# A change to a kernel

A Trainium2 kernel in raw Bass. Each change is traced through the code before it is run; then its result is given, and at the end why.

## The inputs

From the reference program:

~~~python
D_MODEL = 1024
BATCH = 1
SEQ = 256
DEPTH = 2
CHUNK = 64
EPS = 1e-6
LRU_WIDTH = D_MODEL
LRU_BLOCKS = 16
LRU_BLOCK_DIM = LRU_WIDTH // LRU_BLOCKS
LRU_CONV = 4
LRU_C = 8.0
RET_QK_DIM = 256
RET_V_DIM = 512
RET_HEADS = D_MODEL // RET_QK_DIM
RET_QK = RET_HEADS * RET_QK_DIM
RET_V = RET_HEADS * RET_V_DIM
ROPE_BASE = 10000.0
SC_WIDTH = D_MODEL
SC_CONV = 3
D_FF = 2816
SPLIT_SIZES = (LRU_WIDTH, LRU_WIDTH, RET_QK, RET_QK, RET_V, RET_V,
               SC_WIDTH, SC_WIDTH, SC_WIDTH, 3 * D_MODEL)
MIX_IN = sum(SPLIT_SIZES)
DEPTH_2 = 1
HEAD_DIM = 64
N_HEADS_A = 8
N_KV_A = 2
GROUP_A = N_HEADS_A // N_KV_A
WINDOW_A = 128
N_HEADS_B = 8
DILATED_PATTERNS = ((128, 1), (512, 4), (2048, 16))
WIDTH_A = N_HEADS_A * HEAD_DIM
WIDTH_B = N_HEADS_B * HEAD_DIM
D_MIX = WIDTH_A + WIDTH_B
KV_WIDTH_A = N_KV_A * HEAD_DIM
D_IN_PROJ = WIDTH_A + 2 * KV_WIDTH_A + 3 * WIDTH_B
N_BIAS_HEADS = N_HEADS_A + N_HEADS_B
NUM_BUCKETS = 32
MAX_DISTANCE = 1024
D_FF_2 = 4 * D_MODEL
def setup_inputs(seed=0):
    out = dict(first_inputs(seed))
    for name, value in second_inputs(seed + 1).items():
        if name != "x":
            out[name + "_2"] = value
    return out
def setup_inputs(seed=0):
    import zlib
    import numpy as np
    out = dict(_drawn_inputs(seed))
    spreads = {}
    factors = {'lru_b_a': 8.0,
     'lru_b_x': 8.0,
     'ffn2_pre_g': 3.499,
     'ffn2_post_g': 4.916,
     'g_pre_mix_2': 3.913,
     'sink_a_2': 8.0,
     'g_out_a_2': 33.301,
     'g_out_b_2': 34.359,
     'g_post_mix_2': 17.157,
     'g_pre_mlp_2': 20.73,
     'g_post_mlp_2': 26.655,
     'b_ple_gate_2': 38.738,
     'g_post_ple_2': 36.418}
    for name, (base, spread) in spreads.items():
        noise = np.random.default_rng([zlib.crc32(name.encode()), seed]).standard_normal(out[name].shape)
        drawn = base * np.exp(spread * noise) if base else spread * noise
        out[name] = __import__('jax').numpy.asarray(drawn.astype(out[name].dtype))
    for name, factor in factors.items():
        out[name] = (out[name] * factor).astype(out[name].dtype)
    return out
~~~

## The kernel

This version passes the check below. Parts that the changes do not touch are left out, as marked.

~~~python
from contextlib import ExitStack
import numpy as np
import concourse.bass as bass
from concourse import mybir
F32 = mybir.dt.float32
F32R = mybir.dt.float32r
I32 = mybir.dt.int32
ALU = mybir.AluOpType
ACT = mybir.ActivationFunctionType
AX_X = mybir.AxisListType.X
ds = bass.ds
P = 128
S = 256
D = 1024
DEPTH = 2
EPS = 1e-6
CHUNK = 64
HEADS = 4
HV = 512
D_FF = 2816
TT = S // P
KD = D // P
SLOTC = 256
FFN_PAIRS = D_FF // SLOTC
FIRST_PAIRS = 8
# ... lines 26 to 32 stand in the diff
          ("mix_out", 4)]
# ... lines 34 to 36 left out
AT = {}
for _name, _n in STAGES:
    AT[_name] = MIX0 + sum(n for m, n in STAGES[:len(AT)])
FFN2 = MIX0 + sum(n for _, n in STAGES)
SLOTS = FFN2 + FFN_SLOTS
RAW, SPLIT = 3, 3
MC = {"xa": 0, "ya": 1024, "q": 2048, "k": 3072, "v": 4096, "g": 6144, "sb": 8192, "sc": 9216,
# ... lines 44 to 47 left out
B_IN, B_O, B_UP, B_DN, B_UP2, B_DN2, B_GATE, B_END = (B0 + n for n in (0, 9, 13, 21, 29, 37, 46, 50))
# ... lines 49 to 53 left out
IN_BANK = (0, 1, 2, 7, 0, 1, 0, 1, 0)
# ... lines 55 to 61 left out
ENTRY = [0]
for _l in range(DEPTH):
# ... lines 64 to 81 stand in the diff
        if due(n) is not None:
            order.append(n + 2)
        if n in EARLY:
# ... lines 85 to 92 stand in the diff
assert sorted(ORDER) == list(range(B_END))
# ... lines 94 to 104 stand in the diff
    def at(self, l, k):
        return l * self.per + (self.primed + k)
class Chain:
    def __init__(self, eng, sem):
        self.eng, self.sem, self.n = eng, sem, 0
    def done(self, ins):
        ins.then_inc(self.sem, 1)
        self.n += 1
        self.eng.wait_ge(self.sem, self.n)
# ... lines 114 to 118 left out
    half = 128
# ... lines 120 to 137 left out
def build(nc, t, out, scratch):
    ctx = ExitStack()
    with ctx:
        def sb(name, shape, dt=F32):
            return ctx.enter_context(nc.sbuf_tensor(name, shape, dt))
        def sem(name):
            return ctx.enter_context(nc.semaphore(name))
        def signal(name, per, primed=0):
            return Signal(sem(name), per, primed)
# ... lines 147 to 151 left out
        u_hi, u_lo = u[:, 0, :, :], u[:, 1, :, :]
        h_hi = sb("h_hi", [P, 16, S], F32R)
        h_lo = sb("h_lo", [P, 16, S], F32R)
# ... lines 155 to 164 stand in the diff
        gain_row = sb("gain_row", [P, D])
        pre_gain = sb("pre_gain", [P, D])
# ... lines 167 to 169 left out
        ident = sb("ident", [P, P])
# ... lines 171 to 177 left out
        ps = ctx.enter_context(nc.psum_tensor("ps", [P, 8, 512], F32))
# ... lines 179 to 182 left out
        rows, bias_rows = a1[0:32, D:2 * D], a0[0:32, 0:D]
        angle = probs[:, :, :].rearrange("p a n -> p (a n)")[:, 0:2 * S].rearrange("p (r n) -> p r n", r=2)
        xa_pad = a0[:, :].rearrange("p (k n) -> p k n", n=S + 3)
# ... lines 186 to 203 left out
        h_parts = [(flat(h_hi[:, 8 * i:8 * i + 8, :]), flat(h_lo[:, 8 * i:8 * i + 8, :])) for i in range(2)]
# ... lines 205 to 210 stand in the diff
        def half_view(n):
# ... lines 212 to 218 left out
        def row_view(n):
            return [a.rearrange("p (k n) -> p k n", n=D) for a in parts(n)]
# ... lines 221 to 223 left out
        slot_used = sem("slot_used")
# ... lines 225 to 229 left out
        pre_scaled = signal("pre_scaled", 4)
# ... lines 231 to 238 stand in the diff
        gained = signal("gained", 4, -4)
        post_scale = signal("post_scale", 2, -2)
        gain_loaded = signal("gain_loaded", 16, -16)
        pre_gain_loaded = signal("pre_gain_loaded", 16, -16)
        first_row_loaded, ones_ready, first_spread = sem("first_row_loaded"), sem("ones_ready"), sem("first_spread")
        act_ready = signal("act_ready", 2 * FFN_PAIRS, 2)
        mul_ready = signal("mul_ready", 2 * FFN_PAIRS, 2)
        h_ready = signal("h_ready", 2 * FFN_PAIRS)
        gate_summed = signal("gate_summed", 2 * FFN_PAIRS)
        gate_low = signal("gate_low", 2 * FFN_PAIRS)
        up_low = signal("up_low", 2 * FFN_PAIRS)
        vec_turned, vec_ready = sem("vec_turned"), sem("vec_ready")
        lru_w_loaded = signal("lru_w_loaded", 4 * 16)
        xa_ready = signal("xa_ready", 4)
# ... lines 253 to 269 left out
        ret_out = signal("ret_out", HEADS)
# ... lines 271 to 275 left out
        ret_ready = signal("ret_ready", HEADS, 1)
# ... lines 277 to 285 left out
        mix_ready = signal("mix_ready", 4)
# ... lines 287 to 293 left out
        rel_done, rel_ready, rel_stored = sem("rel_done"), sem("rel_ready"), sem("rel_stored")
        act_own, dve_own, pool_own, pool_steps = sem("act_own"), sem("dve_own"), sem("pool_own"), sem("pool_steps")
        b = {n: sem(n) for n in (
# ... lines 297 to 303 stand in the diff
        w_ffn_in = [t["ffn1_w_in"].rearrange(k_major, p=P), t["ffn2_w_in"].rearrange(k_major, p=P)]
# ... lines 305 to 310 left out
        SOURCE = {}
        for l in range(DEPTH):
            for which, base in ((0, l * SLOTS), (1, l * SLOTS + FFN2)):
                w_in, w_o = w_ffn_in[which], w_ffn_out[which]
                for p in range(FFN_PAIRS):
                    n = base + (2 * p if p < FIRST_PAIRS else FFN_IN2 + 2 * (p - FIRST_PAIRS))
                    for part in range(2):
                        c = p * SLOTC + part * D_FF
                        SOURCE[n + part] = w_in[:, l * KD:l * KD + KD, c:c + SLOTC]
# ... lines 320 to 330 stand in the diff
                    if name in V_HALF:
# ... lines 332 to 348 left out
        for part in range(2):
            up, down = (B_UP, B_DN) if part == 0 else (B_UP2, B_DN2)
            for j in range(8):
                c, k = SLOTC * (8 * part + j), 2 * (8 * part + j)
                SOURCE[up + j] = b_w["w_up"][:, :, c:c + SLOTC]
# ... lines 354 to 364 stand in the diff
            return ps[:, 6 + h // 4 % 2, S * tt + 64 * (h % 4):S * tt + 64 * (h % 4) + 64]
        def wide_halves(bank):
            return [ps[:, bank:bank + 2, S * i:S * i + S] for i in range(2)]
# ... lines 368 to 398 left out
        def _(pool):
            own = Chain(pool, pool_own)
            def until(sig, count):
                pool.wait_ge(sig, count)
                pool.sem_inc(pool_steps, 1)
# ... lines 404 to 413 left out
            def boundary(g, by):
                for tt in range(TT):
                    post(g, tt, by)
                    if g != G_GATE:
                        pre(g, tt)
# ... lines 419 to 440 left out
            for l in range(DEPTH):
# ... lines 442 to 479 left out
                boundary(3 * l + 2, 1.0)
# ... lines 481 to 486 stand in the diff
                    pool.wait_ge(rel_stored, 16)
# ... lines 488 to 524 left out
        def _(act):
# ... lines 526 to 540 left out
            def early(n):
                if n in EARLY:
                    head(EARLY[n])
            def post_square(g, q, by):
                if q < 3:
                    act.wait_ge(rows_done.sem, rows_done.at(g, q + 1))
                else:
                    act.wait_ge(slot_used, ENTRY[g])
                A(a5[:, 512 * q:512 * q + 512], row_bank(g, q), ACT.Square, scale=D ** -0.5 / by,
                  accum_out=post_ss[:, q:q + 1]).then_inc(post_sum.sem, 1)
            def pre_squares(g, tt):
                for q in (2 * tt, 2 * tt + 1):
                    if g == 0:
                        act.wait_ge(x_loaded[tt], 16)
                    else:
                        act.wait_ge(x_ready.sem, x_ready.at(g, q + 1))
                    A(a5[:, 512 * q:512 * q + 512], x[:, tt, halves(q)], ACT.Square, scale=D ** -0.5,
                      accum_out=pre_ss[:, q:q + 1]).then_inc(pre_sum.sem, 1)
            def u_heads(g, tt):
                for half in range(2):
                    act.wait_ge(u_turned.sem, u_turned.at(g, 2 * tt + half + 1))
                    A(u_hi[:, 4 * half:4 * half + 4, P * tt:P * tt + P],
                      turned(g, tt, half).rearrange("p (k n) -> p k n", n=P), ACT.Copy).then_inc(u_head.sem, 1)
            def head_copy(g, tt):
                if tt == 0:
# ... lines 566 to 572 stand in the diff
                pre_squares(g, 0)
                post_square(g, 2, by)
                post_square(g, 3, by)
                u_heads(g, 0)
                head(ENTRY[g] + 2)
                pre_squares(g, 1)
                u_heads(g, 1)
                head_copy(g, 0)
# ... lines 581 to 586 stand in the diff
                else:
                    act.wait_ge(slot_used, n + 1)
            def silu(l, which, base, p):
                pair = FFN_PAIRS * which + p
# ... lines 591 to 598 stand in the diff
            def silu_of_sum(l, which, p):
                pair = FFN_PAIRS * which + p
                act.wait_ge(gate_summed.sem, gate_summed.at(l, pair + 1))
                A(act2[:, pair % 2, :], act2[:, pair % 2, :], ACT.Silu).then_inc(act_ready.sem, 1)
# ... lines 603 to 608 left out
            def feed_forward(l, which, base):
                for p in range(FFN_PAIRS):
                    n = base + (2 * p if p < FIRST_PAIRS else FFN_IN2 + 2 * (p - FIRST_PAIRS))
                    ahead(n)
# ... lines 613 to 623 stand in the diff
                        act.dma_start(scratch[:, 0:REL], rel).then_inc(rel_stored, 16)
# ... lines 625 to 630 stand in the diff
                                    A(wave[:, :], angle[:, r2, :], ACT.Sin).then_inc(sines, 1)
# ... lines 632 to 641 left out
            def mixer(l):
                lv = of_layer(l)
                for name, count in STAGES:
                    for j in range(count):
# ... lines 646 to 671 left out
                        if name == "g" and j % 2 == 1:
# ... lines 673 to 678 left out
                            act.sem_inc(ret_sum.sem, 1)
                            own.restart()
                        ahead(n)
# ... lines 682 to 687 stand in the diff
                        elif name == "ga" and j % 2 == 1:
# ... lines 689 to 733 left out
            head(4)
# ... lines 735 to 745 stand in the diff
                if HOME[j] is None:
                    A(v_attn[:, :, S * (j // 8):S * (j // 8) + S], ps[:, IN_BANK[j], :].rearrange("p (t n) -> p t n", t=TT),
                      ACT.Copy).then_inc(b["proj_ready"], 1)
# ... lines 749 to 815 left out
            for part in range(2):
                for j in range(16 + part):
# ... lines 818 to 827 left out
                    if j < 8:
                        p = 8 * part + j
# ... lines 830 to 836 stand in the diff
# ... lines 837 to 848 left out
        def _(dve):
            V = nc.vector
            own = Chain(dve, dve_own)
            def rest(n, only=None):
                i = POS[n]
                for c in range(2):
                    if only is None or only == c:
                        part = slice(c * size(n) // 2, (c + 1) * size(n) // 2)
                        dve.wait_ge(heads_done, 2 * i + c + 1)
                        V.tensor_tensor(parts(n)[1][:, part], raw[i % RAW][:, part], parts(n)[0][:, part], ALU.subtract)\
                         .then_inc(split_done, 1)
# ... lines 860 to 862 left out
            def early(n):
                if n in EARLY:
                    rest(EARLY[n])
            def emptied(n):
                if n in HEADSLOT:
                    dve.wait_ge(head_turned.sem, head_turned.at(HEADSLOT[n][0], 1))
                else:
                    dve.wait_ge(slot_used, n + 1)
            def gain_half(g, q):
                dve.wait_ge(post_sum.sem, post_sum.at(g, q + 1))
                V.tensor_tensor(rescaled[:, q // 2, halves(q)], row_bank(g, q), gain_row[:, halves(q)], ALU.mult)\
                 .then_inc(gained.sem, 1)
            def add(g, q):
                tt = q // 2
                dve.wait_ge(post_scale.sem, post_scale.at(g, tt + 1))
                dve.wait_ge(gained.sem, gained.at(g, 2 * tt + 2))
                V.scalar_tensor_tensor(x[:, tt, halves(q)], rescaled[:, tt, halves(q)], post_rs[:, tt:tt + 1],
                                       x[:, tt, halves(q)], ALU.mult, ALU.add).then_inc(x_ready.sem, 1)
            def pre_gains(g, tt):
                for q in (2 * tt, 2 * tt + 1):
                    if g > 0:
                        dve.wait_ge(x_ready.sem, x_ready.at(g, q + 1))
                    V.tensor_tensor(rescaled[:, tt, halves(q)], x[:, tt, halves(q)], pre_gain[:, halves(q)], ALU.mult)\
                     .then_inc(pre_gained.sem, 1)
            def pre_scales(g, tt):
                dve.wait_ge(pre_scale.sem, pre_scale.at(g, tt + 1))
                for q in (2 * tt, 2 * tt + 1):
                    dve.wait_ge(pre_gained.sem, pre_gained.at(g, q + 1))
                    V.tensor_scalar(rescaled[:, tt, halves(q)], rescaled[:, tt, halves(q)], pre_rs[:, tt:tt + 1], None,
                                    ALU.mult).then_inc(pre_scaled.sem, 1)
# ... lines 893 to 897 left out
            def u_rests(g, tt):
                u_rest(g, tt, 0)
                u_rest(g, tt, 1)
            def boundary(g):
# ... lines 902 to 918 left out
                u_rests(g, 1)
# ... lines 920 to 925 stand in the diff
            def hidden(l, which, base, p):
# ... lines 927 to 933 left out
                else:
# ... lines 935 to 937 left out
                    V.tensor_tensor(up, up, act2[:, pair % 2, :], ALU.mult).then_inc(mul_ready.sem, 1)
                dve.wait_ge(mul_ready.sem, mul_ready.at(l, pair + 1))
                k = slice(2 * p, 2 * p + 2) if p < FIRST_PAIRS else slice(2 * (p - FIRST_PAIRS), 2 * (p - FIRST_PAIRS) + 2)
# ... lines 941 to 947 stand in the diff
                else:
                    dve.sem_inc(gate_summed.sem, 1)
            def feed_forward(l, which, base):
                own.restart()
                for p in range(FFN_PAIRS):
# ... lines 953 to 958 left out
                    if which == 1 and l == DEPTH - 1 and p == 4:
                        dve.wait_ge(rel_done, 1)
                        V.tensor_tensor(rel, ps[0:NHEAD, 4, 0:REL], allowed, ALU.add).then_inc(rel_ready, 1)
# ... lines 962 to 967 stand in the diff
# ... lines 968 to 989 left out
            def mix_rests(l, e):
                for tt in range(TT):
                    dve.wait_ge(mix_head.sem, mix_head.at(l, 2 * e + tt + 1))
                    ks, tok = slice(4 * e, 4 * e + 4), slice(P * tt, P * tt + P)
                    V.tensor_tensor(u_lo[:, ks, tok], half_bank(e, tt).rearrange("p (k n) -> p k n", n=P),
# ... lines 995 to 1001 stand in the diff
                        m = AT[name] + j - MIX0
# ... lines 1003 to 1030 left out
                        if name in ("g", "sc") and (m - 35) % 2 == 0 and 0 <= (m - 35) // 2 < HEADS:
# ... lines 1032 to 1037 left out
                            ins.then_inc(ret_ready.sem, 1)
# ... lines 1039 to 1044 stand in the diff
                                own.done(V.tensor_scalar(tiles(a1)[:, c, :], xa_pad[:, c, 3:3 + S],
# ... lines 1046 to 1151 left out
                own.done(V.tensor_scalar(arg, arg, PI_IN, -PI_IN, ALU.min, ALU.max))
# ... lines 1153 to 1163 stand in the diff
                    rest(n, half)
# ... lines 1165 to 1239 left out
            for part in range(2):
                for j in range(16 + part):
                    n = (B_UP if part == 0 else B_UP2) + j
                    ahead(n)
                    if n == B_DN2 + 4:
                        dve.wait_ge(b["p_head"], 1)
                        V.tensor_tensor(u_lo[:, 0:2, :], ps[:, 0, :].rearrange("p (a n) -> p a n", a=2), u_hi[:, 0:2, :],
# ... lines 1247 to 1255 stand in the diff
                    early(n)
            g = G_GATE
            dve.wait_ge(gain_loaded.sem, gain_loaded.at(g, 16))
# ... lines 1259 to 1302 left out
        def _(pe):
            M = nc.tensor.matmul
            def split_part(n, i):
                pe.wait_ge(split_done, 2 * POS[n] + i + 1)
# ... lines 1307 to 1316 left out
            def wide_slot(n, bank0):
                hi, lo = col_view(n)
                for a, k in [(a, k) for a in range(2) for k in range(KD)]:
                    if a == 0 and k % 4 == 0:
                        split_part(n, k // 4)
                    c = slice(P * a, P * a + P)
                    M(ps[:, bank0 + a, :], hi[:, k, c], u[:, :, k, :], start=k == 0, stop=False)
                    ins = M(ps[:, bank0 + a, 0:S], lo[:, k, c], u_hi[:, k, :], start=False, stop=k == KD - 1)
                ins.then_inc(slot_used, 1)
# ... lines 1326 to 1340 left out
            def row_slot(n, ks, act_hi, act_lo, first, last, bank0=4):
                row_part(n, ks, act_hi, act_lo, range(TT), first, last, bank0).then_inc(slot_used, 1)
            def last_rows(n, k0, act_hi, act_lo, done, bank0=4, ready=None, late=None):
                for tt in range(TT):
# ... lines 1345 to 1353 left out
                    for half in range(2):
                        for k in range(2):
                            if tt == 0 and half == 0:
                                split_part(n + 1, k)
                            for a, (stat, mov) in enumerate(((act_hi, hi), (act_hi, lo), (act_lo, hi))):
# ... lines 1359 to 1364 stand in the diff
                for _ in range(n):
                    M(ps[:, bank, 0:P], ident[:, :], ident[:, :], start=True, stop=True)
            def turn(g, tt):
                src, ready = (x, x_ready) if g == G_GATE else (rescaled, pre_scaled)
                for k in range(KD):
                    if k % 4 == 0:
                        pe.wait_ge(ready.sem, ready.at(g, 2 * tt + k // 4 + 1))
                    ins = nc.tensor.transpose(turned(g, tt, k // 4)[:, P * (k % 4):P * (k % 4) + P],
# ... lines 1373 to 1419 stand in the diff
                    if which == 1 and l == DEPTH - 1 and p == 4:
                        pe.wait_ge(consts_loaded, 48)
                        M(ps[0:NHEAD, 4, 0:REL], table, onehot, start=True, stop=True).then_inc(rel_done, 1)
# ... lines 1423 to 1435 left out
                    pe.wait_ge(vec_ready, 1)
# ... lines 1437 to 1447 stand in the diff
                if c >= 4:
                    pe.wait_ge(lru_acts.sem, lru_acts.at(l, c - 3))
# ... lines 1450 to 1500 left out
            def turn_mixed(l, e):
                for tt in range(TT):
                    pe.wait_ge(mixed.sem, mixed.at(l, 2 * e + tt + 1))
                    for i in range(4):
                        ins = nc.tensor.transpose(half_bank(e, tt)[:, P * i:P * i + P],
                                                  columns_of(a5, e, tt)[:, P * i:P * i + P], ident[:, :])
                    ins.then_inc(mix_turned.sem, 1)
# ... lines 1508 to 1525 left out
            def mixer(l):
                for name, count in STAGES:
                    for j in range(count):
# ... lines 1529 to 1536 left out
                        if name in V_HALF:
                            if name == "v0" and j == 0:
                                pe.wait_ge(lru_acts.sem, lru_acts.at(l, KD))
                            if name == "v1" and j == 0:
                                pe.wait_ge(v_ready0.sem, v_ready0.at(l, 1))
# ... lines 1542 to 1557 stand in the diff
                                turn_mixed(l, 0)
# ... lines 1559 to 1570 stand in the diff
            pe.wait_ge(ones_ready, 1)
# ... lines 1572 to 1716 left out
            last_rows(B_O + 2, 4, h_hi, h_lo, rows_done.sem, 0, [(b["o_ready"], 3), (b["o_ready"], 4)])
            enter(G_UP)
            for part in range(2):
# ... lines 1720 to 1735 stand in the diff
# ... lines 1736 to 1779 left out
~~~

## The check

Each version is built for the chip and then run in the instruction-level simulator with its race detector on. The run must end, and the outputs must be finite and agree with the reference within bounds. A version can fail by a data race, a semaphore race, a deadlock, NaN or inf, wrong values, a read of memory that it has not written, or a refusal by the build. The simulator fills memory that was never written with NaN and refuses most reads of bytes that still belong to an earlier tile.

## Change 1, to the kernel above

~~~diff
--- before.py
+++ after.py
@@ -26,7 +26,7 @@
 LAST_PAIRS = FFN_PAIRS - FIRST_PAIRS
 FFN_IN2 = 3 * FIRST_PAIRS
 FFN_OUT2 = FFN_IN2 + 2 * LAST_PAIRS
-FFN_SLOTS = FFN_OUT2 + LAST_PAIRS + 1
+FFN_SLOTS = FFN_OUT2 + LAST_PAIRS
 MIX0 = FFN_SLOTS
 STAGES = [("xa", 4), ("q", 4), ("k", 4), ("ya", 4), ("v0", 4), ("ga", 4), ("v1", 4), ("lru_out", 4), ("g", 8),
           ("sc", 4), ("sh", 4), ("gb", 4), ("ret_out", 8), ("sb", 4), ("gc", 4), ("sc_out", 4),
@@ -64,18 +64,25 @@
     ENTRY += [_l * SLOTS + MIX0, _l * SLOTS + FFN2, (_l + 1) * SLOTS]
 ENTRY += [B_UP, B_GATE]
 G_UP, G_GATE = len(ENTRY) - 2, len(ENTRY) - 1
+THREE_ROWS, THREE_HEADS = range(1, G_UP), range(1, G_UP - 1)
 HEADSLOT = {}
 for _g, _c in enumerate(ENTRY):
-    HEADSLOT[_c], HEADSLOT[_c + 1] = (_g, 0), (_g, 1)
+    for _i in range(3 if _g in THREE_HEADS else 2):
+        HEADSLOT[_c + _i] = (_g, _i)
 ASIDE = {_c + 1: _g for _g, _c in enumerate(ENTRY)}
+LENT = {ENTRY[_g] for _g in THREE_ROWS}
 EARLY = {}
 for _l in range(DEPTH):
     for _base in (_l * SLOTS, _l * SLOTS + FFN2):
+        EARLY[_base + 2 * FIRST_PAIRS + 4] = _base + FFN_SLOTS
         EARLY[_base + FFN_OUT2 - 4] = _base + FFN_SLOTS + 1
+    EARLY[_l * SLOTS + AT["ret_out"] + 5] = _l * SLOTS + FFN2
     EARLY[_l * SLOTS + AT["gc"] + 1] = _l * SLOTS + FFN2 + 1
 EARLY[B_DN2 + 5] = B_GATE + 1
 def due(n):
-    return n + 2 if n not in HEADSLOT and n - 1 not in ASIDE and n + 2 < B_END and n + 2 not in ASIDE else None
+    if n in HEADSLOT or n - 1 in ASIDE or n - 1 in HEADSLOT and HEADSLOT[n - 1][1] == 2:
+        return None
+    return n + 2 if n + 2 < B_END and n + 2 not in ASIDE and n + 2 not in LENT else None
 def split_order():
     order = [0, 1, 2, 3, 4]
     for n in range(2, B_END):
@@ -85,8 +92,10 @@
             order.append(EARLY[n])
         if n == B_O - 1:
             order.append(B_UP + 1)
-        if n + 1 in HEADSLOT and n + 1 not in ASIDE:
+        if n + 1 in ENTRY:
             order += [m for m in (n + 3, n + 4, n + 5) if m < B_END]
+            if n + 3 in HEADSLOT:
+                order.append(n + 6)
     return order
 ORDER = split_order()
 POS = {n: i for i, n in enumerate(ORDER)}
@@ -94,11 +103,10 @@
 RING, FORMER = {}, {}
 _last = {}
 for _n in range(B_END):
-    if _n not in ASIDE:
+    if _n not in ASIDE and _n not in LENT:
         RING[_n] = len(RING) % SPLIT
         FORMER[_n] = _last.get(RING[_n])
         _last[RING[_n]] = _n
-HALF_SLOTS = {l * SLOTS + base + FFN_OUT2 + i for l in range(DEPTH) for base in (0, FFN2) for i in range(2)}
 class Signal:
     def __init__(self, sem, per, primed=0):
         self.sem, self.per, self.primed = sem, per, primed
@@ -155,10 +163,9 @@
         with ExitStack() as shared:
             a0 = shared.enter_context(nc.sbuf_tensor("a0", [P, 8 * (S + 3)], F32))
             a3 = shared.enter_context(nc.sbuf_tensor("a3", [P, 2048], F32))
-        side_lo = sb("side_lo", [P, 8 * (S + 3)], F32R)
-        side_hi = sb("side_hi", [P, 2048], F32R)
+        lent_lo = sb("lent_lo", [P, 8 * (S + 3)], F32R)
+        lent_hi = sb("lent_hi", [P, 2048], F32R)
         a1, a2, a4, a5 = (sb(f"a{i}", [P, 2048]) for i in (1, 2, 4, 5))
-        print("ADDR", a0.addr, side_lo.addr) if 0 else None
         act2 = sb("act2", [P, 2, 512])
         mul2 = sb("mul2", [P, 2, 512])
         probs = sb("probs", [P, 2, 384])
@@ -205,6 +212,8 @@
         def parts(n):
             if n in ASIDE:
                 return h_parts[0 if ASIDE[n] == G_GATE else 1]
+            if n in LENT:
+                return lent_hi[:, :], lent_lo[:, 0:2048]
             return w_hi[RING[n]][:, :], w_lo[RING[n]][:, :]
         def col_view(n):
             return [a.rearrange("p (k n) -> p k n", n=SLOTC) for a in parts(n)]
@@ -231,8 +240,8 @@
         u_turned = signal("u_turned", 4)
         u_head = signal("u_head", 4)
         u_ready = signal("u_ready", 4)
-        head_mm = signal("head_mm", 1)
-        head_rows = signal("head_rows", 2)
+        head_mm = signal("head_mm", 2)
+        head_rows = signal("head_rows", 4)
         head_turned = signal("head_turned", 1)
         rows_done = signal("rows_done", 3, -3)
         post_sum = signal("post_sum", 4, -4)
@@ -297,7 +306,7 @@
             "proj_ready", "ka_swapped", "v_turned", "v_rows", "bias_loaded", "bias_loaded0", "bias_loaded1",
             "scored", "logits", "row_max", "exps", "turned", "exps_t", "attended", "out_gain_loaded",
             "attn_rows", "attn_sum", "attn_scale", "attn_scaled", "o_turned", "o_head", "o_ready",
-            "relu_ready", "sq_ready", "hid_ready", "p_loaded",
+            "relu_low", "relu_summed", "sq_ready", "hid_ready", "p_loaded",
             "p_turned", "p_head", "p_ready", "brow_loaded", "gate_rows", "gate_in", "gate_ready", "gated", "ple_sum",
             "ple_rows", "ple_gained", "ple_scale", "out_ready", "out_stored", "sink_loaded")}
         k_major = "l (k p) n -> p (l k) n"
@@ -320,11 +329,8 @@
                     k = l * 2 * FFN_PAIRS + 2 * p
                     if p < FIRST_PAIRS:
                         SOURCE[base + 2 * FIRST_PAIRS + p] = w_o[:, k:k + 2, :]
-                    elif p == FIRST_PAIRS:
-                        SOURCE[base + FFN_OUT2] = w_o[:, k:k + 1, :]
-                        SOURCE[base + FFN_OUT2 + 1] = w_o[:, k + 1:k + 2, :]
                     else:
-                        SOURCE[base + FFN_OUT2 + 1 + p - FIRST_PAIRS] = w_o[:, k:k + 2, :]
+                        SOURCE[base + FFN_OUT2 + p - FIRST_PAIRS] = w_o[:, k:k + 2, :]
             for name, count in STAGES:
                 for j in range(count):
                     n = l * SLOTS + AT[name] + j
@@ -354,11 +360,15 @@
                 SOURCE[down + j + (down + j >= B_PLE)] = b_w["w_down"][:, k:k + 2, :]
         SOURCE[B_PLE] = b_w["w_ple_proj"][:, 0:2, :]
         def size(n):
-            return 1024 if n in HALF_SLOTS else 2048
+            return 2048
         def row_bank(g, q):
             return ps[:, q if g == G_UP else 4 + q, :]
         def turned(g, tt, half):
             return ps[:, 4 + 2 * tt + half, :]
+        def third_rows(tt):
+            return act2[:, 1, S * tt:S * tt + S]
+        def plain_gate(l, which, p):
+            return p == 0 or p == 1 and 3 * l + 2 * which in THREE_HEADS
         def band(h):
             return (a1 if h % BANDS < 5 else a2)[:, (h % 5) * BIASW:(h % 5 + 1) * BIASW]
         def attended(h, tt):
@@ -481,6 +491,7 @@
                 gains(3 * l + 2, gain_of("ffn2_post_g", l),
                       gain_of("ffn1_pre_g", l + 1) if l + 1 < DEPTH else gain_of("g_pre_mix_2", 0))
                 if l == DEPTH - 1:
+                    until(slot_used, ENTRY[3 * l + 2] + 3)
                     pool.dma_start(table, t["rel_bias_table_2"]).then_inc(consts_loaded, 16)
                     pool.dma_start(onehot, t["onehot"]).then_inc(consts_loaded, 16)
                     pool.dma_start(allowed, t["allowed"]).then_inc(consts_loaded, 16)
@@ -566,7 +577,13 @@
                     act.wait_ge(head_mm.sem, head_mm.at(g, 1))
                 else:
                     act.wait_ge(slot_used, ENTRY[g] + 2)
-                A(mul2[:, tt, :], ps[:, 4 + 2 * tt, :], ACT.Copy).then_inc(head_rows.sem, 1)
+                A(mul2[:, tt, :], ps[:, 4 + 2 * tt, :], ACT.Copy).then_inc(head_rows.sem, 1 if g in THREE_HEADS else 2)
+            def third_copy(g, tt):
+                if tt == 0:
+                    act.wait_ge(head_mm.sem, head_mm.at(g, 2))
+                else:
+                    act.wait_ge(slot_used, ENTRY[g] + 3)
+                A(third_rows(tt), ps[:, 5 + 2 * tt, 0:S], ACT.Copy).then_inc(head_rows.sem, 1)
             def boundary(g, by):
                 post_square(g, 0, by)
                 post_square(g, 1, by)
@@ -581,6 +598,26 @@
                 head(ENTRY[g] + 3)
                 head(ENTRY[g] + 4)
                 head_copy(g, 1)
+            def long_boundary(g, by):
+                n = ENTRY[g]
+                post_square(g, 0, by)
+                post_square(g, 1, by)
+                pre_squares(g, 0)
+                head(n + 2)
+                post_square(g, 2, by)
+                u_heads(g, 0)
+                post_square(g, 3, by)
+                pre_squares(g, 1)
+                head(n + 3)
+                u_heads(g, 1)
+                head_copy(g, 0)
+                head(n + 4)
+                if g in THREE_HEADS:
+                    third_copy(g, 0)
+                head_copy(g, 1)
+                if g in THREE_HEADS:
+                    third_copy(g, 1)
+                    head(n + 5)
             def emptied(n):
                 if n in HEADSLOT:
                     act.wait_ge(head_turned.sem, head_turned.at(HEADSLOT[n][0], 1))
@@ -591,8 +628,8 @@
                 n = base + (2 * p if p < FIRST_PAIRS else FFN_IN2 + 2 * (p - FIRST_PAIRS))
                 emptied(n)
                 act.wait_ge(mul_ready.sem, mul_ready.at(l, pair - 1))
-                if p == 0:
-                    A(act2[:, pair % 2, :], ps[:, 4, :], ACT.Silu).then_inc(act_ready.sem, 1)
+                if plain_gate(l, which, p):
+                    A(act2[:, pair % 2, :], ps[:, 4 + 2 * p, :], ACT.Silu).then_inc(act_ready.sem, 1)
                 else:
                     A(act2[:, pair % 2, :].rearrange("p (a n) -> p a n", a=2), wide_halves(0)[1], ACT.Copy)\
                      .then_inc(gate_low.sem, 1)
@@ -613,11 +650,13 @@
                     silu(l, which, base, p)
                     early(n)
                     ahead(n + 1)
+                    if plain_gate(l, which, p):
+                        act.sem_inc(gate_low.sem, 1)
+                    else:
+                        silu_of_sum(l, which, p)
                     if p > 0:
-                        silu_of_sum(l, which, p)
                         up_lows(l, which, base, p)
                     else:
-                        act.sem_inc(gate_low.sem, 1)
                         act.sem_inc(up_low.sem, 1)
                     if which == 1 and l == DEPTH - 1 and p == 5:
                         act.wait_ge(rel_ready, 1)
@@ -625,6 +664,7 @@
                     if p == FIRST_PAIRS - 1:
                         for r in range(FIRST_PAIRS):
                             ahead(base + 2 * FIRST_PAIRS + r)
+                            early(base + 2 * FIRST_PAIRS + r)
                             if which == 0 and l == 0 and r == 1:
                                 act.wait_ge(angles, 1)
                                 for r2, wave in enumerate((sin2, cos2)):
@@ -682,6 +722,7 @@
                         if name in ("xa", "ya", "sc") or name in ("ga", "g", "gb", "gc") and j % 2 == 1:
                             emptied(n)
                         if name == "xa":
+                            pv = ps[:, 4 + j if j < 3 else bank, :].rearrange("p (a n) -> p a n", a=2)
                             A(xa_pad[:, pair, 3:3 + S], pv, ACT.Copy).then_inc(xa_ready.sem, 1)
                         elif name == "ya":
                             A(tiles(a2)[:, pair, :], pv, ACT.Gelu_apprx_tanh).then_inc(gelu_ready.sem, 1)
@@ -735,11 +776,11 @@
             head_copy(0, 1)
             for l in range(DEPTH):
                 feed_forward(l, 0, l * SLOTS)
-                boundary(3 * l + 1, 0.5)
+                long_boundary(3 * l + 1, 0.5)
                 mixer(l)
-                boundary(3 * l + 2, 1.0)
+                long_boundary(3 * l + 2, 1.0)
                 feed_forward(l, 1, l * SLOTS + FFN2)
-                boundary(3 * l + 3, 0.5)
+                long_boundary(3 * l + 3, 0.5)
             HOME = ((a3, 0), (a3, 512), (a4, 0), (a3, 1024), (a4, 512), None, (a3, 1536), (a4, 1024), None)
             def projected(j):
                 emptied(B_IN + j)
@@ -830,7 +871,11 @@
                         emptied(n)
                         if p >= 2:
                             act.wait_ge(b["sq_ready"], p - 1)
-                        A(act2[:, p % 2, :], ps[:, (9 + p) % 4, :], ACT.Relu).then_inc(b["relu_ready"], 1)
+                        if p < 2:
+                            A(act2[:, p % 2, :], ps[:, 4 + p, :], ACT.Copy).then_inc(b["relu_low"], 1)
+                        else:
+                            A(act2[:, p % 2, :].rearrange("p (a n) -> p a n", a=2), wide_halves(2 * (p % 2))[1], ACT.Copy)\
+                             .then_inc(b["relu_low"], 1)
                     early(n)
             for q in range(2 * TT):
                 post_square(G_GATE, q, 1.0)
@@ -920,6 +965,30 @@
                 rest(n + 2)
                 rest(n + 3)
                 rest(n + 4)
+            def long_boundary(g):
+                n = ENTRY[g]
+                dve.wait_ge(gain_loaded.sem, gain_loaded.at(g, 16))
+                gain_half(g, 0)
+                gain_half(g, 1)
+                add(g, 0)
+                add(g, 1)
+                dve.wait_ge(pre_gain_loaded.sem, pre_gain_loaded.at(g, 16))
+                pre_gains(g, 0)
+                pre_scales(g, 0)
+                rest(n + 2, 0)
+                u_rests(g, 0)
+                gain_half(g, 2)
+                gain_half(g, 3)
+                add(g, 2)
+                add(g, 3)
+                pre_gains(g, 1)
+                rest(n + 2, 1)
+                pre_scales(g, 1)
+                u_rests(g, 1)
+                rest(n + 3)
+                rest(n + 4)
+                if g in THREE_HEADS:
+                    rest(n + 5)
             def split(src, hi, lo, sig):
                 own.done(V.tensor_copy(hi, src))
                 V.tensor_tensor(lo, src, hi, ALU.subtract).then_inc(sig, 1)
@@ -941,7 +1010,7 @@
                 split(mul2[:, pair % 2, :].rearrange("p (a n) -> p a n", a=2), h_hi[:, k, :], h_lo[:, k, :], h_ready.sem)
             def gate_sum(l, which, p):
                 pair = FFN_PAIRS * which + p
-                if p > 0:
+                if not plain_gate(l, which, p):
                     dve.wait_ge(gate_low.sem, gate_low.at(l, pair + 1))
                     gate = act2[:, pair % 2, :].rearrange("p (a n) -> p a n", a=2)
                     V.tensor_tensor(gate, wide_halves(0)[0], gate, ALU.add).then_inc(gate_summed.sem, 1)
@@ -962,6 +1031,9 @@
                     if p == FIRST_PAIRS - 1:
                         for r in range(FIRST_PAIRS):
                             ahead(base + 2 * FIRST_PAIRS + r)
+                            if which == 1 and l == DEPTH - 1 and r == 4:
+                                dve.wait_ge(rel_stored, 16)
+                            early(base + 2 * FIRST_PAIRS + r)
                             if which == 0 and l == 0 and r == FIRST_PAIRS - 2:
                                 dve.wait_ge(vec_turned, 1)
                                 V.tensor_copy(vec[:, :, :], ps[:, 0, 0:KD * NVEC].rearrange("p (k v) -> p k v", v=NVEC))\
@@ -995,7 +1067,6 @@
                                     u_hi[:, ks, tok], ALU.subtract).then_inc(mix_ready.sem, 1)
             def mixer(l):
                 lv = of_layer(l)
-                own.done(V.memset(xa_pad[:, :, 0:3], 0.0))
                 for name, count in STAGES:
                     for j in range(count):
                         n = l * SLOTS + AT[name] + j
@@ -1039,6 +1110,9 @@
                         if (name, j) in (("sc_out", 3), ("mix_out", 1)):
                             mix_rests(l, 0 if name == "sc_out" else 1)
                         ahead(n)
+                        if (name, j) == ("xa", 2):
+                            emptied(n)
+                            own.done(V.memset(xa_pad[:, :, 0:3], 0.0))
                         for i in {("xa", 2): (0, 1), ("xa", 3): (2,), ("q", 0): (3,)}.get((name, j), ()):
                             dve.wait_ge(xa_ready.sem, xa_ready.at(l, i + 1))
                             for c in (2 * i, 2 * i + 1):
@@ -1153,11 +1227,11 @@
             dve.sem_inc(angles, 1)
             for l in range(DEPTH):
                 feed_forward(l, 0, l * SLOTS)
-                boundary(3 * l + 1)
+                long_boundary(3 * l + 1)
                 mixer(l)
-                boundary(3 * l + 2)
+                long_boundary(3 * l + 2)
                 feed_forward(l, 1, l * SLOTS + FFN2)
-                boundary(3 * l + 3)
+                long_boundary(3 * l + 3)
                 own.restart()
             def later(s):
                 for n, half in LATER.get(s, ()):
@@ -1247,9 +1321,15 @@
                                         ALU.subtract).then_inc(b["p_ready"], 1)
                     if j < 8:
                         p = 8 * part + j
-                        dve.wait_ge(b["relu_ready"], p + 1)
-                        V.tensor_tensor(mul2[:, p % 2, :], act2[:, p % 2, :], act2[:, p % 2, :], ALU.mult)\
-                         .then_inc(b["sq_ready"], 1)
+                        dve.wait_ge(b["relu_low"], p + 1)
+                        if p < 2:
+                            dve.sem_inc(b["relu_summed"], 1)
+                        else:
+                            low = act2[:, p % 2, :].rearrange("p (a n) -> p a n", a=2)
+                            V.tensor_tensor(low, wide_halves(2 * (p % 2))[0], low, ALU.add).then_inc(b["relu_summed"], 1)
+                            dve.wait_ge(b["relu_summed"], p + 1)
+                        V.scalar_tensor_tensor(mul2[:, p % 2, :], act2[:, p % 2, :], 0.0, act2[:, p % 2, :], ALU.max,
+                                               ALU.mult).then_inc(b["sq_ready"], 1)
                         dve.wait_ge(b["sq_ready"], p + 1)
                         split(mul2[:, p % 2, :].rearrange("p (a n) -> p a n", a=2), h_hi[:, 2 * j:2 * j + 2, :],
                               h_lo[:, 2 * j:2 * j + 2, :], b["hid_ready"])
@@ -1359,6 +1439,28 @@
                                 ins = M(ps[:, bank0 + 2 * tt + half, :], stat[:, k0 + 2 + k, tok],
                                         mov[:, k, 512 * half:512 * half + 512], start=False, stop=k == 1 and a == 2)
                         ins.then_inc(slot_used if tt == 1 and half == 1 else done, 1)
+            def long_rows(g, n, k0, act_hi, act_lo, waits):
+                for tt in range(TT):
+                    for i in range(2):
+                        if waits[i] is not None:
+                            pe.wait_ge(*waits[i][tt])
+                        ins = row_part(n + i, (k0 + 2 * i, k0 + 2 * i + 1), act_hi, act_lo, (tt,), False, False, 4)
+                        if tt == 1:
+                            ins.then_inc(slot_used, 1)
+                    if waits[2] is not None:
+                        pe.wait_ge(*waits[2][tt])
+                    tok = slice(P * tt, P * tt + P)
+                    hi, lo = row_view(n + 2)
+                    for half in range(2):
+                        for k in range(2):
+                            if tt == 0 and half == 0:
+                                split_part(n + 2, k)
+                            for a, (stat, mov) in enumerate(((act_hi, hi), (act_hi, lo), (act_lo, hi))):
+                                ins = M(ps[:, 4 + 2 * tt + half, :], stat[:, k0 + 4 + k, tok],
+                                        mov[:, k, 512 * half:512 * half + 512], start=False, stop=k == 1 and a == 2)
+                        ins.then_inc(slot_used if tt == 1 and half == 1 else rows_done.sem, 1)
+                        if tt == 1 and half == 0:
+                            turn(g, 0)
             def bank(i):
                 return [ps[:, i, 0:S], ps[:, i, S:2 * S]]
             def keep_warm(n, bank=3):
@@ -1373,47 +1475,56 @@
                                               src[:, tt, P * k:P * k + P], ident[:, :])
                     if k % 4 == 3:
                         ins.then_inc(u_turned.sem, 1)
-            def head_slot(g, i, tt, turn_next=False):
+            def head_slot(g, i, tt, turn_at=None):
                 n = ENTRY[g] + i
                 hi, lo = col_view(n)
                 tok = slice(P * tt, P * tt + P)
-                dst = ps[:, 4 + 2 * tt, S * i:S * i + S]
+                dst = ps[:, 4 + 2 * tt, S * i:S * i + S] if i < 2 else ps[:, 5 + 2 * tt, 0:S]
                 for k in range(KD):
                     if k % 4 == 0:
                         split_part(n, k // 4)
                         pe.wait_ge(u_ready.sem, u_ready.at(g, 2 * tt + k // 4 + 1))
-                    if k == 6 and turn_next:
+                    if k == turn_at:
                         turn(g, 1)
                     for a, (stat, mov) in enumerate(((u_hi, hi), (u_hi, lo), (u_lo, hi))):
                         ins = M(dst, stat[:, k, tok], mov[:, k, :], start=k == 0 and a == 0, stop=k == KD - 1 and a == 2)
                 return ins
             def enter(g):
-                turn(g, 0)
+                if g not in THREE_ROWS:
+                    turn(g, 0)
                 head_slot(g, 0, 0)
-                head_slot(g, 1, 0, turn_next=True).then_inc(head_mm.sem, 1)
-                for i in range(2):
+                if g in THREE_HEADS:
+                    head_slot(g, 1, 0).then_inc(head_mm.sem, 1)
+                    head_slot(g, 2, 0, turn_at=4).then_inc(head_mm.sem, 1)
+                else:
+                    head_slot(g, 1, 0, turn_at=6).then_inc(head_mm.sem, 2)
+                for i in range(3 if g in THREE_HEADS else 2):
                     head_slot(g, i, 1).then_inc(slot_used, 1)
             def turn_back(g, banks):
+                for tt in range(TT):
+                    pe.wait_ge(head_rows.sem, head_rows.at(g, 2 * tt + 2))
                 for i, bk in enumerate(banks):
                     for tt in range(TT):
-                        if i == 0:
-                            pe.wait_ge(head_rows.sem, head_rows.at(g, tt + 1))
+                        rows = mul2[:, tt, S * i:S * i + S] if i < 2 else third_rows(tt)
                         for a in range(2):
                             o = S * a + P * tt
-                            ins = nc.tensor.transpose(ps[:, bk, o:o + P], mul2[:, tt, S * i + P * a:S * i + P * a + P],
-                                                      ident[:, :])
+                            ins = nc.tensor.transpose(ps[:, bk, o:o + P], rows[:, P * a:P * a + P], ident[:, :])
                 ins.then_inc(head_turned.sem, 1)
             def pair_slots(l, which, base, p):
                 pair = FFN_PAIRS * which + p
                 n = base + (2 * p if p < FIRST_PAIRS else FFN_IN2 + 2 * (p - FIRST_PAIRS))
                 if p > 1:
                     pe.wait_ge(gate_summed.sem, gate_summed.at(l, pair))
-                wide_slot(n, 0)
-                if p == 1:
+                    wide_slot(n, 0)
+                    pe.wait_ge(mul_ready.sem, mul_ready.at(l, pair))
+                    wide_slot(n + 1, 2)
+                elif plain_gate(l, which, p):
+                    wide_slot(n + 1, 2)
+                    turn_back(3 * l + 2 * which, (4, 5, 6))
+                else:
+                    wide_slot(n, 0)
                     turn_back(3 * l + 2 * which, (4, 5))
-                else:
-                    pe.wait_ge(mul_ready.sem, mul_ready.at(l, pair))
-                wide_slot(n + 1, 2)
+                    wide_slot(n + 1, 2)
             def feed_forward(l, which, base):
                 for p in range(1, FIRST_PAIRS):
                     pair_slots(l, which, base, p)
@@ -1437,11 +1548,8 @@
                 for p in range(FIRST_PAIRS, FFN_PAIRS):
                     pair_slots(l, which, base, p)
                 first = FFN_PAIRS * which + FIRST_PAIRS
-                pe.wait_ge(h_ready.sem, h_ready.at(l, first + 1))
-                for i in range(2):
-                    row_slot(base + FFN_OUT2 + i, (i,), h_hi, h_lo, False, False)
-                pe.wait_ge(h_ready.sem, h_ready.at(l, first + 2))
-                last_rows(base + FFN_OUT2 + 2, 2, h_hi, h_lo, rows_done.sem, late=(h_ready.sem, h_ready.at(l, first + 3)))
+                long_rows(3 * l + 1 + 2 * which, base + FFN_OUT2, 0, h_hi, h_lo,
+                          [[(h_ready.sem, h_ready.at(l, first + i + 1))] * TT for i in range(3)])
             def lru_gate(l, c):
                 pe.wait_ge(xc_ready.sem, xc_ready.at(l, c + 1))
                 pe.wait_ge(lru_w_loaded.sem, lru_w_loaded.at(l, 64))
@@ -1542,16 +1650,14 @@
                                 pe.wait_ge(v_ready1.sem, v_ready1.at(l, 1))
                             row_slot(n, (2 * j, 2 * j + 1), u_hi, u_lo, j == 0, j == 3)
                         elif name == "mix_out":
-                            if j < 2:
+                            if j == 0:
                                 pe.wait_ge(mix_ready.sem, mix_ready.at(l, 2))
-                                if j == 0:
-                                    pe.wait_ge(ret_ready.sem, ret_ready.at(l, HEADS))
-                                row_slot(n, (2 * j, 2 * j + 1), u_hi, u_lo, j == 0, False)
-                                if j == 0:
-                                    turn_mixed(l, 1)
-                            elif j == 2:
-                                last_rows(n, 4, u_hi, u_lo, rows_done.sem,
-                                          ready=[(mix_ready.sem, mix_ready.at(l, 3 + tt)) for tt in range(TT)])
+                                pe.wait_ge(ret_ready.sem, ret_ready.at(l, HEADS))
+                                row_slot(n, (0, 1), u_hi, u_lo, True, False)
+                                turn_mixed(l, 1)
+                            elif j == 1:
+                                second = [(mix_ready.sem, mix_ready.at(l, 3 + tt)) for tt in range(TT)]
+                                long_rows(3 * l + 2, n, 2, u_hi, u_lo, [None, second, second])
                         elif name in ROW_FORM:
                             row_form(l, name, j)
                             if name == "sc_out" and j == 2:
@@ -1559,12 +1665,14 @@
                         else:
                             if name == "sc":
                                 pe.wait_ge(g_ready.sem, g_ready.at(l, j + 5))
-                            elif name != "xa":
+                            elif name == "q" and j == 3:
+                                pe.wait_ge(xa_ready.sem, xa_ready.at(l, 4))
+                            elif name not in ("xa", "q"):
                                 before = EMPTIED[BEFORE[name]]
                                 pe.wait_ge(before.sem, before.at(l, j + 1))
                             column_slot(n, bank((2 + j) % 4), u_hi, u_lo)
-                            if name == "xa" and j == 2:
-                                turn_back(3 * l + 1, (2, 3))
+                            if name == "xa" and j == 3:
+                                turn_back(3 * l + 1, (4, 5, 6))
                         if name in ("g", "sc") and (m - 34) % 2 == 0 and 0 <= (m - 34) // 2 < HEADS:
                             turn_head(l, (m - 34) // 2)
             pe.wait_ge(first_row_loaded, 16)
@@ -1720,16 +1828,16 @@
                 for j in range(8):
                     p = 8 * part + j
                     n = (B_UP if part == 0 else B_UP2) + j
-                    if p >= 4:
-                        pe.wait_ge(b["relu_ready"], p - 3)
                     if n not in HEADSLOT:
-                        column_slot(n, bank((9 + p) % 4), u_hi, u_lo)
+                        if p >= 4:
+                            pe.wait_ge(b["relu_summed"], p - 1)
+                        wide_slot(n, 2 * (p % 2))
                     if p == 2:
-                        turn_back(G_UP, (1, 2))
+                        turn_back(G_UP, (4, 5))
                 for j in range(8):
                     n = (B_DN if part == 0 else B_DN2) + j
                     if n == B_DN2 + 4:
-                        pe.wait_ge(b["relu_ready"], 16)
+                        pe.wait_ge(b["relu_summed"], 16)
                         pe.wait_ge(b["p_loaded"], 16)
                         for c in range(2):
                             for tt in range(TT):
~~~

### Trace

1. Hunks in order.
 - FFN_SLOTS loses one slot (the half slots go). THREE_ROWS = 1..G_UP-1 and THREE_HEADS = 1..G_UP-2. HEADSLOT gets up to three entries per boundary, and LENT = {ENTRY[g]}.
 - EARLY, due, split_order, RING and HALF_SLOTS change. side_lo/side_hi become lent_lo/lent_hi, and parts() returns them for LENT.
 - head_mm is 2 per boundary and head_rows 4. relu_ready becomes relu_low and relu_summed.
 - SOURCE for the second down part changes; size is always 2048; third_rows lives in act2[:,1,:].
 - Pool waits slot_used before the constants' DMAs.
 - ACT gains third_copy, long_boundary, plain_gate, the xa pv banks and relu_low.
 - DVE gains long_boundary, early in the down slots, a wait on rel_stored, a moved memset of xa_pad, and relu_summed.
 - PE gains long_rows, head_slot turn_at, enter, turn_back, pair_slots, the mixer changes and a wide B_UP.

2. Slot counts. D_FF = 2816 gives FFN_PAIRS 11, FIRST 8, LAST 3, FFN_IN2 24, FFN_OUT2 30, FFN_SLOTS 33. The down slots at 30, 31 and 32 hold pairs 8, 9 and 10, two K tiles each. G_UP: ENTRY has 1 + 6 + 2 = 9 entries, so G_UP = 7 and G_GATE = 8. THREE_ROWS = 1..6, THREE_HEADS = 1..5 (G_UP - 1 = 6 is excluded). ENTRY[6] = 2*SLOTS = B0, which is B_IN; it has three rows, two head slots and a lent ENTRY.

3. Does boundary 6 have consistent head counts? head_copy increments 2 when g is not in THREE_HEADS: two copies give 4 per boundary. In THREE_HEADS it is 1+1+1+1 = 4. turn_back waits for at(g, 2) and at(g, 4). For g = 6, one copy gives 2. For g = 3 the ACT order is head_copy 0, third_copy 0 (2), head_copy 1, third_copy 1 (4). head_mm: 1+1, or 2 at once. These agree.

4. Split order around ENTRY = E (g in THREE_HEADS). At n = E-1, due(E-1) would give E+1, an ASIDE slot, so None; due(E-2) = E is LENT, so None. ENTRY then adds E+2, E+3, E+4, and E+5 because E+2 is in HEADSLOT. due(E), due(E+1) and due(E+2) are None (head slots). due(E+3): n-1 = E+2 is HEADSLOT with index 2, so None. due(E+4) = E+6. All of E+2..E+5 are covered and E+6 follows. For g = 6, E+2, E+3, E+4 are added; due(E+2) has n-1 = E+1 in ASIDE, so None; due(E+3) = E+5. For g = 0: E = 0, and the list begins [0..4]; due(2): n-1 = 1 is ASIDE, None; due(3) = 5. Good.
 LENT E comes from EARLY: base+20 gives base+33 (E of g = 1, and for the second feed forward ENTRY[3]); ret_out+5 gives l*SLOTS+FFN2 (ENTRY[2]). ENTRY[6] comes from the last base FFN2+20. ASIDE E+1 comes from FFN_OUT2-4 = 26 as before. LENT excludes 7, whose B_UP is an ordinary ring slot: due(B_UP-2) supplies it. The list at n = B_UP-1 gives +2, +3, +4 with B_UP+2 not a head slot. The sorted assert holds on these counts.

5. Do ACT, DVE and the order list agree at the boundary? ACT heads: n+2, n+3, n+4, n+5. DVE rests: n+2 in halves, n+3, n+4, n+5. Both match. In the feed forward, ahead(n) then early(n) both sides; the split order appends due before EARLY. base+20 is r = 4: ACT ahead then early, DVE ahead then early. For ret_out+5 in the mixer, the early calls stand on unprinted lines but serve gc+1 today; those for sides in the up slots (26 = an up slot of pair 9) keep their calls. ENTRY[6] at r = 4 of l = DEPTH-1, which = 1 waits for rel_stored on DVE.

6. Ring depth of three: at the boundary E+2..E+5 are four slots, RING skips E and E+1. E+2 takes ring k, E+3, E+4, and E+5 re-uses E+2's buffer. E+5's FORMER is E+2, a head slot released at slot_used E+3. ACT head(n+5) is placed after third_copy(g,1), which waits slot_used ENTRY+3. That closes the overwriting. E+2 re-uses E-1's ring; E-1 is the last down slot. ACT head(n+2) comes before post_square(g,3), the one that waits slot_used >= ENTRY. So is E-1 in use when E+2's head is written? RING over ordered slots: ..., E-3, E-2, E-1, E+2, E+3, E+4. With SPLIT = 3, E+2 shares E-3's buffer, E+3 E-2's and E+4 E-1's. long_rows releases E-3 and E-2 with their tt = 1 parts and E-1 at the end. The wait on FORMER is presumably in head. Cycle question: head(n+2) needs slot_used E-2 count. PE's order is tt0 (three slots), tt1 slots E-3 and E-2, then E-1 half 0, then turn(g,0), then half 1. turn(g,0) waits pre_scaled, which needs rows tt0, pre_squares(0), DVE adds, and the pre_gains; the only slot that ACT's head(n+2) waits for is E-3, issued before the turn. post_square(g,2) needs rows_done 3 (tt1 half 0), issued before the turn. u_heads(0) waits u_turned, after the turn. post_square 3 waits slot_used ENTRY, after it. No cycle.

7. DVE in the same window: gain_half 0 and 1, adds, pre_gains 0, pre_scales 0, rest(n+2,0), u_rests 0, then gain_half 2. rest(n+2,0) needs ACT head(n+2), which precedes u_heads. post_scale.at(g, 1) comes from Pool after post_sum.at(g, 2). Closed. The Pool's boundary does post tt0, pre tt0, post tt1, pre tt1; ACT's squares follow q0, q1, pre 0, q2, q3, pre 1. Fine.

8. Where does turn(g,0) write? turned(g,0,half) = banks 4 and 5. row_bank(g,0..1) are also 4 and 5, still being read? Banks 4 and 5 hold rows tt0; gain_half 0,1 and post_square 0,1 read them. pre_scaled follows the gains and adds on DVE; post_scale follows post_sum 0,1 from ACT. Ordered. The half 1 of tt1 writes bank 7 while gain_half reads 6: separate banks. turn(g,1) writes banks 6 and 7, where rows tt1 were read by q2, q3; pre_scaled at(g,3..4) follows. For the head slots, dst tt0 is bank 4 (i<2) and bank 5 cols 0:256 (i=2). u_ready at 2*tt+k//4+1: head slot 0 starts after u_ready 1 has read bank 4; k<4 only. Slot 2 writes bank 5 after u_ready 2. For tt1, dst banks 6 and 7, after u_ready 4 from slot 0 onward; bank 7 by i = 2. turn at 4 in slot 2 of tt0 waits pre_scaled(1), needing nothing from head_mm. ACT: u_heads(1) precedes head_copy(0). Good. has_written: head_slot 1 start in bank 4 clears slot 0's bits, whose group is finished. The turn between k's uses other banks.

9. third_rows(tt) is act2[:,1,:], live until turn_back. In the feed forward pair 1 of g: pair parity. which = 1: FFN_PAIRS*1 = 11, pair 11 is odd, so p = 0 uses act2[:,1,:]! Entry 2 (l=0, which=1) and entry 5 are THREE_HEADS. silu for p = 0 writes act2[:, 11 % 2 = 1], from bank 4; it first does emptied(n): n in HEADSLOT waits head_turned, i.e. turn_back finished reading. Closed. For which = 0, p = 1 uses index 1, later still. Boundary write of third_copy into act2[:,1]: earlier readers are pair 10's or 21's mul on DVE; slot parity 21 is odd. That mul precedes h_ready of the last pair, which PE waits before the last down slot. Closed.

10. Heads turned: (4,5,6): gate of p0 = bank 4 and i = 1 is bank 5. In a feed forward slots E+0 = gate 0, E+1 = up 0, E+2 = gate of p = 1: bank 6 = 4+2p. Right. Turn_back writes 4, 5 and 6 after head_rows 4; ACT's copies read 4, 5, 6, 7. But u_lo's and others' reads have ended. In p = 1 wide_slot(n+1, 2) uses banks 2,3 before turn_back; slot_used increments in order: E, E+1, E+2 by heads, then n+1 = E+3. Good. Then p = 2 waits gate_summed at pair 2. The up of pair 1 comes from wide banks 2,3, as before. Pair 0 and 1 down to banks 4..7 begin at p = 8 down slots, first row with start; the silu read of bank 6 is earlier than h_ready. For g=0 plain_gate(p=1): 0 not in THREE_HEADS, so wide_slot(n,0), turn_back (4,5), wide_slot(n+1,2). mul_ready wait for p=1 is gone, as pair 0's up is bank 5 there. In the second FFN, banks 2,3 before p = 1: earlier mixer use has ended at mix_out j = 0, which waits `mix_ready.at(l, 2)`.

11. gate_low signals: the plain case adds an ACT sem_inc, one per pair; gate_sum on DVE sem_incs gate_summed for plain pairs without waiting. act_ready: two increments per pair in others (primed 2, 2 per pair)? Plain p = 0 had act_ready from silu only: signal act_ready per 2*FFN_PAIRS = 22 for both halves, so one per pair. Plain p = 1 skips silu_of_sum, one increment. Consistent. PE's gate_summed.at(pair) at p = 2 needs 2: DVE sem_inc for p 1. sem_inc on DVE is by the sequencer, but for plain pairs nothing in banks 0/1 was read.

12. Mixer: turn_back after xa j = 3 writes 4, 5, 6; j = 3 uses bank (2+3)%4 = 1, read as `bank`. xa 0..2 are read from 4, 5, 6. PE q j = 0 uses bank 2, 1 → 3, 2 → 0, 3 → bank 1, which xa j = 3 filled; the new wait is xa_ready 4. For q 0..2 banks 2, 3, 0: unused by xa now. k j waits BEFORE q. xa_pad memset sits after `emptied` at j = 2, and a0 is no longer aliased to new weights since lent_lo has its own address? "with ExitStack() as shared" frees a0 and a3, so lent_lo takes a0's bytes and lent_hi takes a3's. Thus LENT weights at E overwrite a0 and a3.

13. So who reads a0 (xa_pad) and a3 around the time? For ENTRY[2], EARLY at ret_out+5: a0/a3 uses must be finished; the mixer's retention uses of a3 stand on omitted lines. The memset moves because E = ENTRY[1] lives there during the head slots; emptied at xa 2 waits head_turned(g1), after the head slots. ACT writes xa_pad after emptied too. For ENTRY[6], a0 holds rel/onehot/allowed: Pool waits slot_used ENTRY[5]+3 before loading the constants, since ENTRY[5]'s lent weights live there; DVE waits rel_stored before rest at r = 4, which is after rel_ready p = 4. ACT's head writes lent_hi (a3) at r = 4, after its own rel_stored DMA issue, though not after completion. The half views (rel, allowed) decide; bias_rows is in a0, which only rest writes, and ACT's head lands on a3. PE's reading of table/onehot precedes rel_done. The sines on angle use probs. Closed for the printed part.

14. B_UP: p = 0 and 1 are head slots; turn_back(G_UP,(4,5)) after p = 2's wide_slot to banks 0,1. head copies for G_UP read 4 + 2*tt; row_bank G_UP is 0..3. ACT reads banks 4+p. For p = 2: wait `relu_summed >= 1`; wide in 0,1. p = 3 in 2,3 waits 2... `if n not in HEADSLOT` waits only for p >= 4, relu_summed p-1 = 3 for p = 4: pair 2's sum read. Right. For part 1, j = 0: p = 8, banks 0,1, wait 7; down rows of part 0 lie in default 4..7. Wide banks 0..3 rows G_UP were read before. wide_slot sums: two pieces, 0:S hi*u_hi + lo*u_hi and S:2S hi*u_lo; low + wide gives the total; wide_halves(2*(p%2)) matches. Relu after the sum by max 0 times itself: act2*max(act2,0) = relu squared. One PSUM input per DVE op. At `B_DN2 + 4`, ahead of B_PLE, PE waits relu_summed 16; bank 0 last read by p = 14, bank 2/3 by 15. Fine.

15. Weighing. Every printed count closes. The riskiest new access is the lent pair over a0/a3, closed by slot_used `ENTRY[3 * l + 2] + 3`, `dve.wait_ge(rel_stored, 16)` and `emptied(n)` before the memset. The early load of ENTRY[2] at ret_out+5 over mixer data in a0/a3 rests on omitted lines. The forecast is a pass, with a race there as the leading alternative.

Verdict before the run: it passes the check (chance of passing: 66 in 100).

### Result

The version failed with a data race.

~~~text
PsumBankConflict: PSUM bank conflict (core 0): PE WRITE(ps) and the earlier Activation READ(ps) both use PSUM bank 5, partitions 0-31, and nothing orders them: the earlier instruction is Activation instruction #146 and engine PE is only synchronized with Activation instructions through #145.
Prior Instruction I-1500 : ACT Activation wait:S[head_turned]>=2 out=[dt.float32@a0_set+521:[[2072, 128], [259, 2], [1, 256]]] in=[dt.float32@ps_set+2560:[[4096, 128], [1, 512]], 0, 1, 0] func=ActivationFunctionType.Copy  update:S[xa_ready]++1
Current Instruction I-8728 :  PE Matmult wait:S[lru_w_loaded]>=64 out=[dt.float32@ps_set+2560:[[4096, 128], [1, 256]]] in=[dt.float32@a1_set+256:[[2048, 128], [1, 256]], dt.float32@a2_set+128:[[2048, 128], [1, 128]]] start_tensor_calc=True stop_tensor_calc=True tile_size=(128, 128) tile_position=(0, 0) 
~~~

## Trying a fix

Step 12 moves the xa reads to banks 4 to 6 but leaves out who writes there next. The message has PE writing bank 5 (`ps_set+2560` = 5 * 512) while `ACT.Copy` into `a0_set+521` (2 * 259 + 3, so `pair` 2, xa j = 1) may still read it. The writer's moving operand starts at `a1_set+256`, and it waits for `lru_w_loaded`: this is `lru_gate` with c = 1. Its `xc_ready` wait covers c + 1 tiles, and DVE makes tiles 0 and 1 after `xa_ready` 1 alone. The j = 1 copy gives `xa_ready` 2. The change's `4 + j if j < 3 else bank` set this off. Bank 6 likely has the same gap: tile 2 needs `xa_ready` 2, its j = 2 reader gives 3. The repair must order every gate after all three copies; one wait in `lru_gate` does so without relying on its left-out bank choice. Bank 1 already has its wait at q j = 3.

~~~diff
--- before.py
+++ after.py
@@ -1552,4 +1552,5 @@
                           [[(h_ready.sem, h_ready.at(l, first + i + 1))] * TT for i in range(3)])
             def lru_gate(l, c):
+                pe.wait_ge(xa_ready.sem, xa_ready.at(l, 3))
                 pe.wait_ge(xc_ready.sem, xc_ready.at(l, c + 1))
                 pe.wait_ge(lru_w_loaded.sem, lru_w_loaded.at(l, 64))
~~~

`xa_ready` 3 follows the ACT reads of banks 4, 5 and 6, so any gate bank is free of them. The three copies need `head_turned`, which PE gives after xa j = 3. The existing gate wait already needs the first copy and so the same event, hence no cycle shows. The fourth increment comes from ACT after the counted ones, so it is safe. No count changes. The main risk is a second fault behind this one, above all the lent load of `ENTRY[2]` over `a0` and `a3`, which rests on left-out lines. Chance of passing: 77 in 100.

The patched version passed the check.

The run confirms that PE lacked order behind the xa copies. It does not show bank 6 at fault, which the try called likely from a left-out bank choice; the patched version was not run on a chip. The patch cures the fault and keeps all of change 1. The try says that every gate must come after all three copies, which asks too much: beyond what its `xc_ready` wait proves, a gate needs only the copies out of the banks it writes. So the patch may hold a gate behind copies that it does not need. The wait is repeated at each c, though one before the first gate of a layer would cover the later ones, since PE takes its waits in order.

## Why change 1 failed

The rule is that a PSUM bank's next writer must be ordered behind its reader on another engine. It comes from the message, and the Trainium skill's page on PSUM agrees: TensorE writing while ScalarE reads one bank × quadrant is not arbitrated and raises `PSUM_COLLISION`. Before the change xa was read from banks 2, 3, 0 and 1, and none of these is the bank 5 that gate c = 1 writes. A chip lacks the order too; whether the accesses would overlap in time is not run.

The trace in hindsight. Step 12 went wrong. It recorded "xa 0..2 are read from 4, 5, 6" and then tested only q and k in banks 0 to 3. `lru_gate` was never visited.

The printed code spoke against stopping there. Gates from c = 4 wait `lru_acts.at(l, c - 3)`, which fits a rotation over four banks. v0, whose `row_slot` writes from bank 4, first waits `lru_acts.at(l, KD)`. Both point to gates in banks 4 to 7, though the line that picks the bank is left out.

Some smaller statements are false. Step 14 first gives p = 2 and p = 3 waits on `relu_summed`, then corrects itself: the code waits only `if p >= 4`. Step 6 first says that E+2 re-uses E-1's ring, then rightly gives it E-3's buffer. Step 5 calls slot 26 an up slot, but it is the gate slot of pair 9. Step 10 says that the `mul_ready` wait for p = 1 is gone, but the earlier `pair_slots` had no such wait at p = 1 either. It also puts the first down slots at p = 8, though they follow p = `FIRST_PAIRS - 1` = 7. Step 9 names pair 10 as a reader of `act2[:,1,:]`; 10 % 2 = 0. Step 8 puts the tt = 1 writes after `u_ready` 4 from slot 0 onward, but slot 0's first four k wait only for `u_ready` 3, which is the one that covers bank 6. Step 15's alternative, a race over a0 and a3, was not what the message named, and the patched version keeps that placement and passes.

To carry over. When a change moves a PSUM read to other banks, find the next writer of each new bank and count how many of the reads its waits really prove. A chain through another engine may release two writers after one read.
